# A change to a kernel

A Trainium2 kernel in raw Bass. Each change is traced through the code before it is run; then its result is given, and at the end why.

## The inputs

From the reference program:

~~~python
D_MODEL = 1024
BATCH = 1
SEQ = 256
DEPTH = 2
MLA_HEADS = 8
MLA_Q_RANK = 256
MLA_KV_RANK = 128
MLA_NOPE = 64
MLA_ROPE = 32
MLA_V = 64
ROPE_THETA = 10000.0
GDN_HEADS = 4
GDN_DK = 128
GDN_DV = 128
GDN_CONV = 4
GDN_CHUNK = 64
FOX_HEADS = 8
FOX_DH = 64
FOX_FORGET_BIAS_MEAN = 2.0
N_BRANCH = 3
BRANCH_W = 512
Q_BLOCK = 128
N_EXPERTS = 16
N_GROUPS = 4
TOP_K = 2
GROUP_SCORE_TOPK = 2
D_EXPERT = 512
DN_ALPHA = (2 * DEPTH) ** 0.25
DN_BETA = (8 * DEPTH) ** -0.25
EPS = 1e-6
GDN_QKV = GDN_HEADS * (2 * GDN_DK + GDN_DV)
FOX_QKV = 3 * FOX_HEADS * FOX_DH
IN_SPLITS = (MLA_Q_RANK, MLA_KV_RANK, MLA_ROPE,
             GDN_QKV, GDN_HEADS * GDN_DV, GDN_HEADS, GDN_HEADS,
             FOX_QKV, FOX_HEADS,
             N_BRANCH * D_MODEL)
D_IN = sum(IN_SPLITS)
kernel_name = "hybrid_mla_gdn_fox_grouped_moe_deepnorm"
~~~

The reference program's inputs, by name, type and shape:

~~~text
x: float32 [1, 256, 1024]
positions: int32 [1, 256]
w_in: float32 [2, 1024, 7088]
mla_q_norm: float32 [2, 256]
mla_w_uq: float32 [2, 256, 768]
mla_kv_norm: float32 [2, 128]
mla_w_ukv: float32 [2, 128, 1024]
gdn_conv: float32 [2, 4, 1536]
gdn_a_log: float32 [2, 4]
gdn_dt_bias: float32 [2, 4]
gdn_out_norm: float32 [2, 128]
fox_f_bias: float32 [2, 8]
w_branch: float32 [2, 3, 512, 1024]
w_out: float32 [2, 1024, 1024]
ln1_g: float32 [2, 1024]
ln1_b: float32 [2, 1024]
router_w: float32 [1024, 16]
router_bias: float32 [16]
exp_w_gate: float32 [2, 16, 1024, 512]
exp_w_up: float32 [2, 16, 1024, 512]
exp_w_down: float32 [2, 16, 512, 1024]
ln2_g: float32 [2, 1024]
ln2_b: float32 [2, 1024]
~~~

## The kernel

This version passes the check below. Parts that the changes do not touch are left out, as marked.

~~~python
from contextlib import ExitStack
import concourse.bass as bass
import numpy as np
from concourse import mybir
F32 = mybir.dt.float32
F32R = mybir.dt.float32r
I32 = mybir.dt.int32
ALU = mybir.AluOpType
ACT = mybir.ActivationFunctionType
AX = mybir.AxisListType
P = 128
D, T, L = 1024, 256, 2
TT = T // P
DK = D // P
Q_RANK, KV_RANK, ROPE, NOPE, HV = 256, 128, 32, 64, 64
H = 8
QH = NOPE + ROPE
FXH = 64 + 16
GH, GC = 4, 64
CONV = 4
E, F = 16, 512
CAP = 64
NB = 3
ALPHA = float((2 * L) ** 0.25)
EPS = 1e-6
MLA_SCALE, FOX_SCALE, GDN_SCALE = QH ** -0.5, 64 ** -0.5, 128 ** -0.5
NEG = -1e30
W_COLS = 520
LOADS = [("in", 0, 416), ("in", 416, 512), ("in", 928, 512), ("in", 1440, 512), ("in", 1952, 520),
         ("in", 2472, 512), ("in", 2984, 512), ("in", 3496, 520), ("uq", 0, 768), ("ukv", 0, 1024)]
# ... lines 31 to 33 left out
NSLOT = 3
PRE = len(LOADS)
assert PRE % NSLOT == 0
PAIRS = E // 2
USES = PRE // NSLOT + PAIRS
FREED = [USES, USES, USES + 1]
J_UQ, J_UKV, J_GATE, J_BR, J_OUT = 8, 9, 10, 16, 19
N_FRONT = 8
PIECES = []
for _j in list(range(N_FRONT)) + list(range(J_GATE, J_BR)):
    _n = LOADS[_j][2]
    PIECES += [(_j, c, P) for c in range(0, _n - _n % P, P)]
    PIECES += [(_j, _n - _n % P, _n % P)] if _n % P else []
PIECE = {(j, c): i for i, (j, c, n) in enumerate(PIECES)}
def hi_place(i):
    j, c, n = PIECES[i]
    if j < N_FRONT:
        return ("front", c // P) if n == P else ("small", 1)
    return "small", c // P % 2
HI_BEFORE = {}
for _i in range(len(PIECES)):
    HI_BEFORE[_i] = max((k for k in range(_i) if hi_place(k) == hi_place(_i)), default=None)
C_ID, C_TRIBD, C_ONES, C_ONESBD, C_TRI, C_LVL = 0, 128, 256, 384, 512, 640
LEVELS = (1, 2, 4, 8, 16, 32)
C_CAUS = C_LVL + 128 * len(LEVELS)
C_ROT = C_CAUS + 384
C_SLOT = C_ROT + 128
C_MISC = C_SLOT + CAP
C_END = C_MISC + 32
PR = 2 + 1 + 1 + CONV * 12
R_QN, R_KVN, R_ON, R_CONV = 0, 2, 3, 4
# ... lines 65 to 98 left out
PT_LAG = 3
# ... lines 100 to 135 left out
MIX = interleaved()
FRONT = [f"xa{i}" for i in range(4)] + ["cq", "ckv"] + [f"gp{i}" for i in range(6)] + ["gz0", "gz1", "abT"] + \
    ["fq0", "gab", "fq1", "fk0", "fk1", "crms", "fv0", "fv1", "fT"] + [f"mq{i}" for i in range(4)] + ["ff"] + \
    [f"mr{i}" for i in range(4)] + ["mkr"] + [f"mk{i}" for i in range(4)] + ["mv0", "mv1", "fF"]
BACK = [f"br{n}_{j}" for n in range(NB) for j in range(4)] + ["wo0_0", "wo1_0", "wo0_1", "xb0", "xb1", "wo1_1", "rt", "xb2", "xb3", "rp"]
NBANK = 8
FIXED = {"XG0": 0, "XG1": 1, "XT0": 0, "XT1": 1, "Y0": 4, "Y1": 5, "Y2": 6, "Y3": 7}
BANK_ORDER = FRONT + MIX + BACK
BANK, BEFORE = {}, [0] * NBANK
for _i, _name in enumerate(BANK_ORDER + list(FIXED)):
# ... lines 146 to 148 left out
PAIR = {"GU0": (2, 0), "HG0": (3, 0), "DN0": (3, 1), "GU1": (2, 1), "XG0": (0, 0), "XG1": (1, 0), "HG1": (3, 2),
        "XT0": (0, 1), "XT1": (1, 1), "DN1": (3, 3)}
PER_PAIR = [2, 2, 2, 4]
AFTER = [BEFORE[b] + PAIRS * (PER_PAIR[b] if b < 4 else 0) for b in range(NBANK)]
DENSE = {"G0": (0, 0), "U0": (1, 0), "G1": (2, 0), "U1": (3, 0), "HT0": (4, 0), "HT1": (5, 0),
         "D0_0": (6, 0), "D0_1": (7, 0), "D1_0": (6, 1), "D1_1": (7, 1)}
PER_DENSE = [1, 1, 1, 1, 1, 1, 2, 2]
EVENTS = """xh_ready hi_made lo_made hi_used rows_ready pad_zero conv_ready silu_ready crstd_ready cn_ready
small_neg small_ln gexp_ready small_ready beta_ready fext_ready mq_ready kr_turned kr_ready gsq_ready
grstd_ready qk_ready gb_ready bb_ready tok_diff tok_exp decay_diff decay_min decay_exp decay_ready qd_ready
y_first ct_ready osq_ready orstd_ready og_ready p_exp p_ready gates_sig merged_ready ln_var ln_rstd ln_scaled
ln_b_mult x_normed_a x_normed_b route_mask xt_hi_made xt_lo_made moe_zero g_made gw_made silu_gate
dense_done_sp lnp_loaded""".split()
def build(nc, x, positions, w_in, w_uq, w_ukv, w_branch, w_out, w_gate, w_up, w_down, router_w,
          param_rows, row_params, ln_params, consts, out):
    ctx = ExitStack()
    with ctx:
        def sb(name, shape, dt=F32):
            return ctx.enter_context(nc.sbuf_tensor(name, shape, dt))
        def sem(name):
            return ctx.enter_context(nc.semaphore(name))
        with nc.sbuf_tensor("W", [P, NSLOT, DK * W_COLS], F32) as W, nc.sbuf_tensor("xT", [P, DK, T], F32) as xT, \
                nc.sbuf_tensor("gate_lo", [P, 16, T], F32) as gate_lo:
            pass
        W_lo = sb("W_lo", [P, NSLOT, DK * W_COLS], F32R)
        xh = sb("xh", [P, DK, T], F32R)
        hi_front = sb("hi_front", [P, DK, 4 * P], F32R)
        cst = sb("cst", [P, C_END])
        x_tok = sb("x_tok", [P, TT, D])
        xl = sb("xl", [P, DK, T], F32R)
        w_hi = sb("w_hi", [P, 2, DK, P], F32R)
# ... lines 180 to 199 left out
        small = sb("small", [P, 6, TT, 16])
# ... lines 201 to 206 left out
        def carve(a, b):
            lo = carved[0]
            carved[0] += a * b
            return gdn_mem[:, lo:lo + a * b].rearrange("p (a b) -> p a b", b=b)
# ... lines 211 to 213 left out
        def slot_mem(s, rows, n):
            flat = W[:, s, 0:rows * n] if s < NSLOT else gdn_mem[:, (s - NSLOT) * DK * F:(s - NSLOT) * DK * F + rows * n]
            return flat.rearrange("p (k n) -> p k n", n=n)
# ... lines 217 to 222 left out
        LT, AT = gA[:, 0:8, :], gA[:, 8:16, :]
        RK, WT = gR[:, 0:8, :], gR[:, 8:16, :]
# ... lines 225 to 228 left out
        KD = cv[:, 4:8, :].rearrange("p a (b c) -> p (a b) c", c=P)
        RV = cv[:, 8:12, :].rearrange("p a (b c) -> p (a b) c", c=P)
# ... lines 231 to 236 left out
        oT = [o_mla, mk[:, 4:8, :], mv[:, :, :].rearrange("p t (a c) -> p (t a) c", c=T)]
# ... lines 238 to 249 left out
        G = hi_front[:, 7, 256:512].rearrange("p (t c) -> p t c", t=TT)
# ... lines 251 to 268 left out
        def level(n):
            return cst[:, C_LVL + P * n:C_LVL + P * n + P]
        def misc(i, lo=0, hi=P, n=1):
            return cst[lo:hi, C_MISC + i:C_MISC + i + n]
        bank = [ctx.enter_context(nc.psum_tensor(f"bank{i}", [P, 512], F32)) for i in range(NBANK)]
        filled = [sem(f"filled{i}") for i in range(NBANK)]
        drained = [sem(f"drained{i}") for i in range(NBANK)]
        ev = {name: sem(name) for name in EVENTS}
# ... lines 277 to 286 left out
        rope_chain, rope_in, rope_sin, rope_ready = sem("rope_chain"), sem("rope_in"), sem("rope_sin"), sem("rope_ready")
        dve_start = sem("dve_start")
        load_seen, turn_seen = sem("load_seen"), sem("turn_seen")
        over_known, over_seen = sem("over_known"), sem("over_seen")
        layer_done, layer_seen, layer_go, stored = sem("layer_done"), sem("layer_seen"), sem("layer_go"), sem("stored")
        def hi_half(i):
            kind, b = hi_place(i)
            n = PIECES[i][2]
            return hi_front[:, :, b * P:b * P + n] if kind == "front" else w_hi[:, b, :, 0:n]
        def piece_of_w(i):
            j, c, n = PIECES[i]
            return slot_mem(j % NSLOT, DK, LOADS[j][2])[:, :, c:c + n]
        def lo_half(i, cols=None):
            j, c, n = PIECES[i]
            return W_lo[:, j % NSLOT, 0:DK * LOADS[j][2]].rearrange("p (k n) -> p k n", k=DK)[:, :, c:c + (cols or n)]
        def view(name):
            return bank[BANK[name][0]]
        def claim(pe, name):
            b, k = BANK[name]
            if k:
                pe.wait_ge(drained[b], k)
            return bank[b]
        def full(name):
            return filled[BANK[name][0]]
        def free(name):
            return drained[BANK[name][0]]
        def arrived(eng, name):
            b, k = BANK[name]
            eng.wait_ge(filled[b], k + 1)
            return bank[b]
        def landed(eng, name):
            b, k = BANK[name]
            eng.wait_ge(drained[b], k + 1)
        def gate_tile(c):
            return gate_lo[:, c, :] if c < 16 else gate_hi[:, c - 16, :]
        def claim_p(pe, i, name):
            b, k = PAIR[name]
            pe.wait_ge(drained[b], i * PER_PAIR[b] + (BEFORE[b] + k))
            return bank[b]
        def arrived_p(eng, i, name):
            b, k = PAIR[name]
            eng.wait_ge(filled[b], i * PER_PAIR[b] + (BEFORE[b] + k + 1))
            return bank[b]
        def landed_p(eng, i, name):
            b, k = PAIR[name]
            eng.wait_ge(drained[b], i * PER_PAIR[b] + (BEFORE[b] + k + 1))
        def full_p(name):
            return filled[PAIR[name][0]]
        def free_p(name):
            return drained[PAIR[name][0]]
        def arrived_d(eng, e, name):
            b, k = DENSE[name]
            eng.wait_ge(filled[b], e * PER_DENSE[b] + (AFTER[b] + k + 1))
            return bank[b]
        def landed_d(eng, e, name):
            b, k = DENSE[name]
            eng.wait_ge(drained[b], e * PER_DENSE[b] + (AFTER[b] + k + 1))
        def overflow(eng, l):
            eng.wait_ge(over_known, l + 1)
            eng.sem_inc(over_seen, 1)
            return eng.value_load(over_flag[0:1, 0:1], min_val=0, max_val=1)
        block = ctx.enter_context(nc.Block())
        N_CONST = 5
# ... lines 350 to 378 left out
                def load_pair(i, first):
                    for odd in range(2):
                        for m, (wt, n) in enumerate(((w_gate, F), (w_up, F), (w_down, D))):
                            s = m if odd else m + NSLOT
                            src = wt[bass.ds(l * E + i * 2 + odd, 1), :, :].rearrange("e (k p) n -> p (e k) n", p=P)
                            if odd:
                                extra = m == 2 and not first
                                sp.wait_ge(w_free[s], l * FREED[m] + i + (PRE // NSLOT + 1 + extra))
                            else:
                                sp.wait_ge(w_free[s], l * PAIRS + i + 1)
                            sp.dma_start(slot_mem(s, src.shape[1], n), src).then_inc(w_loaded[s], 16)
# ... lines 390 to 406 left out
        def _(pe):
            def group(o, pairs, release=None):
                for i, (a, b) in enumerate(pairs):
                    mm = pe.matmul(o, a, b, start=i == 0, stop=i == len(pairs) - 1)
                    if i == 0 and release is not None:
                        mm.then_inc(w_free[release], 1)
                return mm
            def turn(o, src, release=None):
                mm = pe.transpose(o, src, ident)
                if release is not None:
                    mm.then_inc(w_free[release], 1)
                return mm
# ... lines 419 to 422 left out
            with pe.Fori(0, L) as l:
                def weights(j, n):
                    s = j % NSLOT
                    pe.wait_ge(w_loaded[s], l * (16 * USES) + 16 * (j // NSLOT + 1))
                    rows = {J_UQ: 2, J_UKV: 1}.get(j, 4 if J_BR <= j < J_OUT else DK)
                    return W[:, s, 0:rows * n].rearrange("p (k n) -> p k n", n=n)
                def turn_x(kind, first, only=None):
                    tiles = range(4) if only is None else (2 * only, 2 * only + 1)
                    for i in tiles:
                        t, k0 = i // 2, 4 * (i % 2)
                        o = claim(pe, f"{kind}{i}")
                        if kind == "xb":
                            pe.wait_ge(ev["x_normed_b" if i % 2 else "x_normed_a"], t + 1)
                        for k in range(k0, k0 + 4):
                            mm = turn(o[:, (k - k0) * P:(k - k0 + 1) * P], x_tok[:, t, k * P:(k + 1) * P],
                                      first if i == tiles[0] and k == 0 else None)
                        mm.then_inc(full(f"{kind}{i}"), 1)
                turn_x("xa", 2)
                pe.wait_ge(ev["xh_ready"], 4)
                def product(o, i, release=None):
                    hi, lo = hi_half(i), lo_half(i)
                    pe.wait_ge(ev["hi_made"], i + 1)
                    for k in range(DK):
                        mm = pe.matmul(o, hi[:, k, :], xh[:, k, :], start=k == 0, stop=False)
                        if k == 0 and release is not None:
                            mm.then_inc(w_free[release], 1)
                    if i == 0:
                        for b in range(4):
                            landed(pe, f"xa{b}")
                    for k in range(DK):
                        mm = pe.matmul(o, hi[:, k, :], xl[:, k, :], start=False, stop=False)
                    mm.then_inc(ev["hi_used"], 1)
                    pe.wait_ge(ev["lo_made"], i + 1)
                    for k in range(DK):
                        mm = pe.matmul(o, lo[:, k, :], xh[:, k, :], start=False, stop=k == DK - 1)
                    return mm
                def pair(name, i, release=None):
                    o = claim(pe, name)
                    product(o[:, 0:T], i, release)
                    product(o[:, T:2 * T], i + 1).then_inc(full(name), 1)
                pair("cq", 0)
                o = claim(pe, "ckv")
                product(o[:, 0:T], 2)
                product(o[0:ROPE, T:2 * T], 3).then_inc(full("ckv"), 1)
                for i in range(6):
                    j = 1 + i // 2
# ... lines 469 to 471 left out
                o = claim(pe, "abT")
                product(o[0:8, 0:T], PIECE[4, 512]).then_inc(full("abT"), 1)
                def turn_small(name, src, turned_from):
                    landed(pe, turned_from)
                    o = claim(pe, name)
                    for t in range(TT):
                        mm = pe.transpose(o[:, 8 * t:8 * t + 8], src[:, t * P:(t + 1) * P], cst[0:8, C_ID:C_ID + 8])
                    mm.then_inc(full(name), 1)
                pair("fq0", PIECE[5, 0], 4 % NSLOT)
                turn_small("gab", abT, "abT")
# ... lines 482 to 487 left out
                group(o[:, 0:T], [(ones, c_sq[:, 0, :]), (ones, c_sq[:, 1, :])], 6 % NSLOT)
                group(o[:, T:2 * T], [(ones, c_sq[:, 2, :])]).then_inc(full("crms"), 1)
                first = PIECE[7, 0]
                whi, wlo = hi_front, lo_half(first, 512)
                pe.wait_ge(ev["hi_made"], first + 4)
                for t in range(TT):
                    o = claim(pe, f"fv{t}")
# ... lines 495 to 498 left out
                    if t == 1:
                        mm.then_inc(ev["hi_used"], 4)
                    pe.wait_ge(ev["lo_made"], first + 4)
                    for k in range(DK):
                        mm = pe.matmul(o[:, :], xh[:, k, tok], wlo[:, k, :], start=False, stop=k == DK - 1)
                    mm.then_inc(full(f"fv{t}"), 1)
                o = claim(pe, "fT")
                product(o[0:8, 0:T], PIECE[7, 512]).then_inc(full("fT"), 1)
# ... lines 507 to 543 left out
                def step_pe(name):
# ... lines 545 to 680 left out
                    elif name.startswith("gr"):
                        i = int(name[2:])
                        pe.wait_ge(ev["osq_ready"], 1)
                        mm = pe.matmul(o[:, :], ones, EGC[:, 4 * i:4 * i + 4, :].rearrange("p a b -> p (a b)"),
                                       start=True, stop=True)
                    mm.then_inc(full(name), 1)
                for name in MIX:
                    step_pe(name)
                for n in range(NB):
                    j = J_BR + n
                    w = weights(j, 1024)
                    if n == 1:
                        pe.wait_ge(ev["og_ready"], 2)
                    else:
                        for a in range(H):
                            landed(pe, f"O{a + (H if n else 0)}")
                    for i in range(4):
                        o = claim(pe, f"br{n}_{i}")
                        for c in range(2):
                            m = 2 * i + c
                            mm = group(o[:, c * T:(c + 1) * T], [(w[:, k, m * P:(m + 1) * P], oT[n][:, k, :]) for k in range(4)],
                                       (j - 1) % NSLOT if m == 0 else None)
                        mm.then_inc(full(f"br{n}_{i}"), 1)
                pe.wait_ge(ev["merged_ready"], 4)
                def project_out(i, t, release):
                    w = weights(J_OUT + i, 512)
                    o = claim(pe, f"wo{i}_{t}")
                    group(o[:, :], [(merged[:, k, t * P:(t + 1) * P], w[:, k, :]) for k in range(DK)],
                          release).then_inc(full(f"wo{i}_{t}"), 1)
                def route(t):
                    for i in range(2):
                        landed(pe, f"xb{2 * t + i}")
                    return group(view("rt")[:, t * E:(t + 1) * E], [(xT[:, k, t * P:(t + 1) * P], rw[:, k, :]) for k in range(DK)])
# ... lines 714 to 720 left out
                turn_x("xb", (J_OUT + 1) % NSLOT, 1)
                route(1).then_inc(full("rt"), 1)
                pe.wait_ge(ev["route_mask"], 1)
                o = claim(pe, "rp")
                mask = rtt[:, 2, 0:2 * E]
                group(o[:, 0:E], [(tri, mask[:, 0:E])])
                group(o[:, E:2 * E], [(ones, mask[:, 0:E]), (tri, mask[:, E:2 * E])])
                group(o[:, 2 * E:3 * E], [(ones, mask[:, 0:E]), (ones, mask[:, E:2 * E])]).then_inc(full("rp"), 1)
                def gather(names, release=(None, None)):
                    for half, (o, done) in enumerate(names):
                        c = slice(512 * half, 512 * half + 512)
                        for t in range(TT):
                            mm = pe.matmul(o[:, :], G[:, t, :], xt_hi[:, t, c], start=t == 0, stop=False)
                            if t == 0 and release[half] is not None:
                                mm.then_inc(w_free[release[half]], 1)
                            mm = pe.matmul(o[:, :], G[:, t, :], xt_lo[:, t, c], start=False, stop=t == TT - 1)
                        mm.then_inc(done, 1)
                def turn_gathered(o, half):
                    for c in range(4):
                        mm = turn(o[:, c * P:(c + 1) * P], xg[:, 512 * half + c * P:512 * half + (c + 1) * P])
                    return mm
                def scatter(release=(None, None)):
                    done = []
                    for t in range(TT):
                        for half in range(2):
                            mm = pe.matmul(bank[4 + 2 * t + half][:, :], scat[:, t * P:(t + 1) * P],
                                           oe[:, 512 * half:512 * half + 512], start=False, stop=True, skip_group_check=True)
                            if t == 0 and release[half] is not None:
                                mm.then_inc(w_free[release[half]], 1)
                            done.append(mm)
                    return done
# ... lines 752 to 764 left out
                    def weights_e(m, rows, n):
                        if odd:
                            pe.wait_ge(w_loaded[m], l * (16 * USES) + i * 16 + 16 * (PRE // NSLOT + 1))
                        else:
                            pe.wait_ge(w_loaded[s0 + m], l * (16 * PAIRS) + i * 16 + 16)
                        return slot_mem(s0 + m, rows, n)
# ... lines 771 to 822 left out
                        def claim_d(name):
                            b, k = DENSE[name]
                            pe.wait_ge(drained[b], e * PER_DENSE[b] + (AFTER[b] + k))
                            return bank[b]
                        def weights_d(s, rows, n):
                            pe.wait_ge(dense_loaded[s], e * 16 + 16)
                            return W[:, s, 0:rows * n].rearrange("p (k n) -> p k n", n=n)
# ... lines 830 to 857 left out
        def rstd(t):
            return lnst[:, 4 * t + 2:4 * t + 3]
        def halves(ap, n=2):
            return ap.rearrange("p (a b) -> p a b", a=n)
        @block.scalar
        def _(act):
# ... lines 864 to 868 left out
            with act.Fori(0, L) as l:
                count = [0]
                def link(ins):
                    count[0] += 1
                    ins.then_inc(act_chain, 1)
                    act.wait_ge(act_chain, count[0])
                def turned(kind, i):
                    t, k0 = i // 2, 4 * (i % 2)
                    o = arrived(act, f"{kind}{i}")
                    act.activation(xT[:, k0:k0 + 4, t * P:(t + 1) * P], halves(o[:, :], 4), ACT.Copy).then_inc(free(f"{kind}{i}"), 1)
                def make_hi(*pieces):
                    for i in pieces:
                        j, c, n = PIECES[i]
                        if c == 0:
                            act.wait_ge(w_loaded[j % NSLOT], l * (16 * USES) + 16 * (j // NSLOT + 1))
                            act.sem_inc(load_seen, 1)
                        if HI_BEFORE[i] is not None:
                            act.wait_ge(ev["hi_used"], HI_BEFORE[i] + 1)
                        act.activation(hi_half(i), piece_of_w(i), ACT.Copy).then_inc(ev["hi_made"], 1)
                make_hi(0)
                for i in range(4):
                    t, k0 = i // 2, 4 * (i % 2)
                    o = arrived(act, f"xa{i}")
                    act.activation(xh[:, k0:k0 + 4, t * P:(t + 1) * P], halves(o[:, :], 4), ACT.Copy)\
                       .then_inc(ev["xh_ready"], 1)
                make_hi(1, 2, 3)
                o = arrived(act, "cq")
# ... lines 896 to 902 left out
                make_hi(PIECE[1, 2 * P], PIECE[1, 3 * P])
                act.wait_ge(ev["pad_zero"], 1)
                for i in range(6):
                    o = arrived(act, f"gp{i}")
                    act.activation(pre[:, 2 * i:2 * i + 2, 3:3 + T], halves(o[:, :]), ACT.Copy).then_inc(free(f"gp{i}"), 1)
                    first = PIECE[2 + i // 2, 2 * P * (i % 2)]
                    make_hi(first, first + 1)
# ... lines 910 to 914 left out
                o = arrived(act, "abT")
                act.activation(abT, o[0:8, 0:T], ACT.Copy).then_inc(free("abT"), 1)
                for kind, dst, scale, j in (("fq", fq, FOX_SCALE, 6), ("fk", fk, 1.0, 7)):
                    for i in range(2):
                        o = arrived(act, f"{kind}{i}")
                        for r in range(2):
                            ins = act.activation(dst[0:64, 4 * i + r:4 * i + r + 3:2, :], halves(o[64 * r:64 * r + 64, :]),
                                                 ACT.Copy, scale=scale)
                        ins.then_inc(free(f"{kind}{i}"), 1)
                        make_hi(PIECE[j, 2 * P * i], PIECE[j, 2 * P * i + P])
                make_hi(PIECE[7, 512])
                for i in range(3):
                    act.wait_ge(ev["conv_ready"], i + 1)
                    act.activation(cv[:, 4 * i:4 * i + 4, :], cv[:, 4 * i:4 * i + 4, :], ACT.Silu).then_inc(ev["silu_ready"], 1)
                act.preload_act_table_set("natural_log_exp_and_others")
                o = arrived(act, "crms")
                act.activation(c_rstd[:, 0, :], o[:, 0:T], ACT.Ln, scale=1.0 / Q_RANK, bias=eps)
                act.activation(c_rstd[:, 1, :], o[:, T:2 * T], ACT.Ln, scale=1.0 / KV_RANK, bias=eps).then_inc(free("crms"), 1)
                landed(act, "crms")
                act.activation(c_rstd[:, 0:2, :], c_rstd[:, 0:2, :], ACT.Exp, scale=-0.5).then_inc(ev["crstd_ready"], 1)
                for t in range(TT):
                    o = arrived(act, f"fv{t}")
# ... lines 937 to 958 left out
                def exps(a):
                    landed(act, f"S{a}")
                    for i, (lo, hi) in enumerate(((0, P), (P, P + T))):
                        ins = act.activation(sm[:, a % 4, lo:hi], sm[:, a % 4, lo:hi], ACT.Exp, scale=-1.0,
                                             bias=att[:, 0, 2 * a + i:2 * a + i + 1], accum_out=att[:, 1, 2 * a + i:2 * a + i + 1])
                    ins.then_inc(ev["p_exp"], 1)
                def step_act(name):
# ... lines 966 to 1003 left out
                    elif name.startswith("tx") or name.startswith("t1_"):
                        t = int(name[-1])
                        o = arrived(act, name)
                        dst = (X if name.startswith("tx") else T1)[:, 4 * t:4 * t + 4, :]
                        act.activation(dst, halves(o[:, :], 4), ACT.Copy).then_inc(free(name), 1)
                    elif name.startswith("wt"):
                        t = int(name[2:])
                        o = arrived(act, name)
                        act.activation(WT[:, 4 * t:4 * t + 4, :], halves(o[:, :], 4), ACT.Copy, scale=-1.0).then_inc(free(name), 1)
                    elif name.startswith("vn"):
                        r = 64 * (int(name[2:]) % 2)
                        o = arrived(act, name)
                        act.activation(vn[r:r + 64, :], o[r:r + 64, :], ACT.Copy).then_inc(free(name), 1)
                    elif name.startswith("gr"):
                        i = int(name[2:])
# ... lines 1019 to 1029 left out
                def row_exp(t):
                    act.wait_ge(ev["decay_diff"], t + 1)
                    o = arrived(act, f"gcb{t}")
                    act.activation(EGC[:, 4 * t:4 * t + 4, :], halves(o[:, :], 4), ACT.Exp).then_inc(free(f"gcb{t}"), 1)
                for name in MIX:
                    step_act(name)
                arrived(act, f"S{2 * H - 1}")
                act.dma_start(lnp[:, :, :], ln_params[bass.ds(l * 2, 1), :, :].rearrange("l a d -> (l a) d")
                              .partition_broadcast(P)).then_inc(ev["lnp_loaded"], 16)
                for n in range(NB):
                    g = gate_lo[:, 8 * n:8 * n + 8, :] if n < 2 else gate_hi
                    landed(act, f"gate{8 * n + 7}")
                    for i in range(2):
                        act.activation(g[:, 4 * i:4 * i + 4, :], g[:, 4 * i:4 * i + 4, :], ACT.Sigmoid).then_inc(ev["gates_sig"], 1)
                act.preload_act_table_set("natural_log_exp_and_others")
                def norm_rstd(which, t):
                    act.wait_ge(ev["ln_var"], 2 * which + t + 1)
                    link(act.activation(rstd(t), lnst[:, 4 * t + 1:4 * t + 2], ACT.Ln, bias=eps))
                    act.activation(rstd(t), rstd(t), ACT.Exp, scale=-0.5).then_inc(ev["ln_rstd"], 1)
                for t in range(TT):
# ... lines 1050 to 1055 left out
                    turned("xb", 2 * t)
                    act.activation(xt_hi[:, t, :], x_tok[:, t, :], ACT.Copy).then_inc(ev["xt_hi_made"], 1)
                o = arrived(act, "rt")
                act.activation(rtt[:, 0, 0:2 * E], o[:, 0:2 * E], ACT.Sigmoid).then_inc(free("rt"), 1)
                for half in range(2):
                    o = arrived(act, f"XG{half}")
                    act.activation(xg[:, 512 * half:512 * half + 512], o[:, :], ACT.Copy).then_inc(free(f"XG{half}"), 1)
                with act.Fori(0, PAIRS) as i:
                    for odd in range(2):
                        o = arrived_p(act, i, f"GU{odd}")
                        act.activation(hs[0:CAP, :], o[0:CAP, :], ACT.Silu).then_inc(ev["silu_gate"], 1)
                        if odd:
                            for half in range(2):
                                o = arrived_p(act, i, f"XG{half}")
                                act.activation(xg[:, 512 * half:512 * half + 512], o[:, :], ACT.Copy).then_inc(free_p(f"XG{half}"), 1)
                        o = arrived_p(act, i, f"HG{odd}")
                        dst = hT_scat if odd else hT_pair
                        act.activation(dst, o[:, 0:dst.shape[1]], ACT.Copy).then_inc(free_p(f"HG{odd}"), 1)
                with act.If(overflow(act, l)):
                    with act.Fori(0, E) as e:
# ... lines 1076 to 1080 left out
                        for t in range(TT):
                            o = arrived_d(act, e, f"HT{t}")
                            act.activation(hT[:, t, :, :], halves(o[:, :], 4), ACT.Copy).then_inc(drained[DENSE[f"HT{t}"][0]], 1)
                act.preload_act_table_set("natural_log_exp_and_others")
                for t in range(TT):
# ... lines 1086 to 1089 left out
        def _(dve):
# ... lines 1091 to 1095 left out
            def rope_link(ins):
                start[0] += 1
                ins.then_inc(dve_start, 1)
                dve.wait_ge(dve_start, start[0])
# ... lines 1100 to 1115 left out
            with dve.Fori(0, L) as l:
                count = [0]
                def link(ins):
                    count[0] += 1
                    ins.then_inc(dve_chain, 1)
                    dve.wait_ge(dve_chain, count[0])
                dve.tensor_copy(pc[:, :], pcols_all[:, bass.ds(l * PR, PR)])
                link(dve.tensor_copy(rl[:, :], rowb[:, bass.ds(l * 16, 16)]))
                dve.sem_inc(ev["rows_ready"], 1)
                def turned(kind, i):
                    t, k0 = i // 2, 4 * (i % 2)
                    o = arrived(dve, f"{kind}{i}")
                    dve.tensor_copy(xT[:, k0:k0 + 4, t * P:(t + 1) * P], halves(o[:, :], 4)).then_inc(free(f"{kind}{i}"), 1)
# ... lines 1129 to 1134 left out
                def make_lo(*pieces):
                    for i in pieces:
                        dve.wait_ge(ev["hi_made"], i + 1)
                        dve.tensor_tensor(lo_half(i), piece_of_w(i), hi_half(i).bitcast(F32), ALU.subtract).then_inc(ev["lo_made"], 1)
# ... lines 1139 to 1186 left out
                def spread(dst, cols, done):
                    dve.tensor_copy(dst.rearrange("p (t h) c -> p t h c", t=TT),
                                    small[:, 4, :, cols:cols + 4].unsqueeze(3).broadcast_to([P, TT, 4, P])).then_inc(ev[done], 1)
                spread(gB[:, :, :], 0, "gb_ready")
                def both(ap):
                    return ap[64:96, :].unsqueeze(1).broadcast_to([32, 2, T])
# ... lines 1193 to 1209 left out
                def rows4(ap):
                    return ap.unsqueeze(2).broadcast_to([P, 4, P])
                def masks4(ap, n=8):
                    return ap.unsqueeze(1).broadcast_to([P, n, P])
                def probabilities(a):
                    dve.wait_ge(ev["p_exp"], a + 1)
                    link(dve.reciprocal(att[:, 2, 2 * a:2 * a + 2], att[:, 1, 2 * a:2 * a + 2]))
                    for i, (lo, hi) in enumerate(((0, P), (P, P + T))):
                        ins = dve.tensor_scalar(sm[:, a % 4, lo:hi], sm[:, a % 4, lo:hi],
                                                att[:, 2, 2 * a + i:2 * a + i + 1], None, ALU.mult)
                    ins.then_inc(ev["p_ready"], 1)
                def step_dve(name):
# ... lines 1222 to 1303 left out
                    elif name[:3] in ("xd_", "yd_"):
# ... lines 1305 to 1307 left out
                        if name.startswith("xd_2_"):
                            landed(dve, f"tx{t}")
                        dve.tensor_tensor(dst, dst, halves(o[:, :], 4), ALU.subtract).then_inc(free(name), 1)
                    elif name.startswith("ot"):
                        n = int(name[2:])
# ... lines 1313 to 1325 left out
                    elif name == "gr1":
                        og = oT[1].rearrange("p h c -> p (h c)")
                        for i in range(2):
                            dve.wait_ge(ev["orstd_ready"], i + 1)
                            part = og[:, 512 * i:512 * i + 512]
                            link(dve.scalar_tensor_tensor(part, part, pc[:, R_ON:R_ON + 1],
                                                          DEC[:, 4 * i:4 * i + 4, :].rearrange("p a b -> p (a b)"), ALU.mult, ALU.mult))
                            dve.tensor_tensor(part, part, zs[:, 2 * i:2 * i + 2, :].rearrange("p a b -> p (a b)"), ALU.mult)\
                               .then_inc(ev["og_ready"], 1)
                for name in MIX:
                    step_dve(name)
                for n in range(NB):
                    for i in range(4):
                        dve.wait_ge(ev["gates_sig"], 2 * n + i // 2 + 1)
                        g = (gate_lo[:, 8 * n + 2 * i:8 * n + 2 * i + 2, :] if n < 2 else gate_hi[:, 2 * i:2 * i + 2, :])
                        o = arrived(dve, f"br{n}_{i}")
                        m = merged[:, 2 * i:2 * i + 2, :]
                        if n == 0:
                            dve.tensor_tensor(m, halves(o[:, :]), g, ALU.mult).then_inc(free(f"br{n}_{i}"), 1)
                        else:
                            dve.tensor_tensor(brtmp[:, i % 2, :], o[:, :], g.rearrange("p a b -> p (a b)"), ALU.mult)\
                               .then_inc(free(f"br{n}_{i}"), 1)
                            landed(dve, f"br{n}_{i}")
                            ins = dve.tensor_tensor(m, m, halves(brtmp[:, i % 2, :]), ALU.add)
# ... lines 1350 to 1355 left out
                def statistics(t, i):
                    ins = dve.bn_stats(bnst[:, t, i, :], res[:, t, 512 * i:512 * i + 512])
                    if i:
                        link(ins)
                        dve.bn_aggr(lnst[:, 4 * t:4 * t + 2], bnst[:, t, :, :].rearrange("p a b -> p (a b)")).then_inc(ev["ln_var"], 1)
                def norm(which, tiles):
                    dve.wait_ge(ev["lnp_loaded"], 16 * (which + 1))
                    for t in tiles:
                        dve.wait_ge(ev["ln_rstd"], 2 * which + t + 1)
                        a, b = res[:, t, 0:512], res[:, t, 512:D]
                        dve.tensor_scalar(b, b, lnst[:, 4 * t:4 * t + 1], rstd(t), ALU.subtract, ALU.mult).then_inc(ev["ln_scaled"], 1)
                        link(dve.tensor_scalar(a, a, lnst[:, 4 * t:4 * t + 1], rstd(t), ALU.subtract, ALU.mult))
                        link(dve.tensor_tensor(a, a, lnp[:, 0, 0:512], ALU.mult))
                        dve.tensor_tensor(x_tok[:, t, 0:512], a, lnp[:, 1, 0:512], ALU.add).then_inc(ev["x_normed_a"], 1)
                def mixed(i, t):
                    c = slice(512 * i, 512 * i + 512)
                    o = arrived(dve, f"wo{i}_{t}")
                    dve.scalar_tensor_tensor(res[:, t, c], x_tok[:, t, c], ALPHA, o[:, :], ALU.mult, ALU.add)\
                       .then_inc(free(f"wo{i}_{t}"), 1)
                    landed(dve, f"wo{i}_{t}")
                    statistics(t, i)
                def split_x(t):
                    dve.wait_ge(ev["xt_hi_made"], t + 1)
                    dve.tensor_tensor(xt_lo[:, t, :], x_tok[:, t, :], xt_hi[:, t, :].bitcast(F32), ALU.subtract)\
                       .then_inc(ev["xt_lo_made"], 1)
# ... lines 1381 to 1397 left out
                def best(values, n, limit, out_flag):
                    vj = values.rearrange("p (g e) -> p g e", e=4).unsqueeze(2).broadcast_to([P, n, 4, 4])
                    vi = values.rearrange("p (g e) -> p g e", e=4).unsqueeze(3).broadcast_to([P, n, 4, 4])
                    b1 = big[:, 0:16 * n].rearrange("p (g i j) -> p g i j", i=4, j=4)
                    b2 = big2[:, 0:16 * n].rearrange("p (g i j) -> p g i j", i=4, j=4)
                    dve.tensor_tensor(b1, vj, vi, ALU.is_gt)
                    link(dve.tensor_tensor(b2, vj, vi, ALU.is_equal))
                    b2r = big2[:, 0:16 * n].rearrange("p (g m) -> p g m", m=16)
                    link(dve.tensor_tensor(b2r, b2r, misc(12, n=16).unsqueeze(1).broadcast_to([P, n, 16]), ALU.mult))
                    link(dve.tensor_tensor(big[:, 0:16 * n], big[:, 0:16 * n], big2[:, 0:16 * n], ALU.add))
                    link(dve.tensor_reduce(tmp[:, 0:4 * n], big[:, 0:16 * n].rearrange("p (m j) -> p m j", j=4), AX.X, ALU.add))
                    link(dve.tensor_scalar(out_flag, tmp[:, 0:4 * n], limit - 0.5, None, ALU.is_lt))
# ... lines 1410 to 1430 left out
                def col(tile, t, e):
                    return tile[:, t, e:e + 1] if isinstance(e, int) else tile[:, t, bass.ds(e, 1)]
                def gather_matrix(e):
                    for t in range(TT):
                        for odd in range(2):
                            ins = dve.tensor_scalar(G[:, t, CAP * odd:CAP * odd + CAP], cst[:, C_SLOT:C_SLOT + CAP],
                                                    col(slot, t, e + odd), None, ALU.is_equal)
                    ins.then_inc(ev["g_made"], 1)
# ... lines 1439 to 1498 left out
        def _(pool):
            with pool.Fori(0, L) as l:
                pool.memset(pre[:, :, 0:3], 0.0).then_inc(ev["pad_zero"], 1)
                pool.wait_ge(ev["pad_zero"], 1)
                pool.wait_ge(ev["kr_turned"], 1)
                pool.tensor_copy(mk[64:96, :, :], kr[64:96, 1, :].unsqueeze(1).broadcast_to([32, H, T])).then_inc(ev["kr_ready"], 1)
# ... lines 1505 to 1525 left out
                        landed(pool, "gcb0")
                        landed(pool, "gcb1")
                        for t in range(TT):
                            q = cv[:, 0:4, t * P:(t + 1) * P]
                            ins = pool.tensor_tensor(q, q, EGC[:, 4 * t:4 * t + 4, :], ALU.mult)
                        ins.then_inc(ev["qd_ready"], 1)
                for which in range(2):
                    pool.wait_ge(ev["lnp_loaded"], 16 * (which + 1))
                    for t in range(TT):
                        b = res[:, t, 512:D]
                        pool.wait_ge(ev["ln_scaled"], 2 * which + t + 1)
                        pool.tensor_tensor(b, b, lnp[:, 0, 512:D], ALU.mult).then_inc(ev["ln_b_mult"], 1)
                        pool.wait_ge(ev["ln_b_mult"], 2 * which + t + 1)
# ... lines 1539 to 1544 left out
def kernel(x, positions, w_in, mla_q_norm, mla_w_uq, mla_kv_norm, mla_w_ukv, gdn_conv, gdn_a_log, gdn_dt_bias,
# ... lines 1546 to 1549 left out
    def arr(a):
        return np.ascontiguousarray(a)
# ... lines 1552 to 1567 left out
    args = {n: nc.dram_tensor(f"in_{n}", a.shape, mybir.dt.from_np(a.dtype), kind="ExternalInput").ap() for n, a in arrays.items()}
    o = nc.dram_tensor("out", (T, D), F32, kind="ExternalOutput").ap()
# ... lines 1570 to 1573 left out
~~~

## The check

Each version is built for the chip and then run in the instruction-level simulator with its race detector on. The run must end, and the outputs must be finite and agree with the reference within bounds. A version can fail by a data race, a semaphore race, a deadlock, NaN or inf, wrong values, a read of memory that it has not written, or a refusal by the build. The simulator fills memory that was never written with NaN and refuses most reads of bytes that still belong to an earlier tile.

## Change 1, to the kernel above

~~~diff
--- before.py
+++ after.py
@@ -21,6 +21,7 @@
 E, F = 16, 512
 CAP = 64
 NB = 3
+BK = 512 // P
 ALPHA = float((2 * L) ** 0.25)
 EPS = 1e-6
 MLA_SCALE, FOX_SCALE, GDN_SCALE = QH ** -0.5, 64 ** -0.5, 128 ** -0.5
@@ -39,20 +40,26 @@
 FREED = [USES, USES, USES + 1]
 J_UQ, J_UKV, J_GATE, J_BR, J_OUT = 8, 9, 10, 16, 19
 N_FRONT = 8
+def w_cols(j):
+    return LOADS[j][2]
+def w_rows(j):
+    return BK if J_BR <= j < J_OUT else DK
 PIECES = []
-for _j in list(range(N_FRONT)) + list(range(J_GATE, J_BR)):
-    _n = LOADS[_j][2]
+for _j in list(range(N_FRONT)) + list(range(J_GATE, J_OUT)):
+    _n = w_cols(_j)
     PIECES += [(_j, c, P) for c in range(0, _n - _n % P, P)]
     PIECES += [(_j, _n - _n % P, _n % P)] if _n % P else []
 PIECE = {(j, c): i for i, (j, c, n) in enumerate(PIECES)}
 def hi_place(i):
     j, c, n = PIECES[i]
-    if j < N_FRONT:
-        return ("front", c // P) if n == P else ("small", 1)
-    return "small", c // P % 2
+    if j < N_FRONT and n == P:
+        return {f"front{c // P}"}
+    if j < J_BR:
+        return {0, 1} if j >= N_FRONT and c // P % 2 == 0 else {2, 3}
+    return {c // P % 4}
 HI_BEFORE = {}
 for _i in range(len(PIECES)):
-    HI_BEFORE[_i] = max((k for k in range(_i) if hi_place(k) == hi_place(_i)), default=None)
+    HI_BEFORE[_i] = max((k for k in range(_i) if hi_place(k) & hi_place(_i)), default=None)
 C_ID, C_TRIBD, C_ONES, C_ONESBD, C_TRI, C_LVL = 0, 128, 256, 384, 512, 640
 LEVELS = (1, 2, 4, 8, 16, 32)
 C_CAUS = C_LVL + 128 * len(LEVELS)
@@ -153,7 +160,7 @@
 DENSE = {"G0": (0, 0), "U0": (1, 0), "G1": (2, 0), "U1": (3, 0), "HT0": (4, 0), "HT1": (5, 0),
          "D0_0": (6, 0), "D0_1": (7, 0), "D1_0": (6, 1), "D1_1": (7, 1)}
 PER_DENSE = [1, 1, 1, 1, 1, 1, 2, 2]
-EVENTS = """xh_ready hi_made lo_made hi_used rows_ready pad_zero conv_ready silu_ready crstd_ready cn_ready
+EVENTS = """oh_made o_mla_lo ol_made xh_ready hi_made lo_made hi_used rows_ready pad_zero conv_ready silu_ready crstd_ready cn_ready
 small_neg small_ln gexp_ready small_ready beta_ready fext_ready mq_ready kr_turned kr_ready gsq_ready
 grstd_ready qk_ready gb_ready bb_ready tok_diff tok_exp decay_diff decay_min decay_exp decay_ready qd_ready
 y_first ct_ready osq_ready orstd_ready og_ready p_exp p_ready gates_sig merged_ready ln_var ln_rstd ln_scaled
@@ -290,15 +297,20 @@
         over_known, over_seen = sem("over_known"), sem("over_seen")
         layer_done, layer_seen, layer_go, stored = sem("layer_done"), sem("layer_seen"), sem("layer_go"), sem("stored")
         def hi_half(i):
-            kind, b = hi_place(i)
-            n = PIECES[i][2]
-            return hi_front[:, :, b * P:b * P + n] if kind == "front" else w_hi[:, b, :, 0:n]
+            j, c, n = PIECES[i]
+            place = hi_place(i)
+            if j < N_FRONT and n == P:
+                return hi_front[:, :, c:c + n]
+            q = min(place)
+            return w_hi[:, q // 2, 4 * (q % 2):4 * (q % 2) + w_rows(j), 0:n]
         def piece_of_w(i):
             j, c, n = PIECES[i]
-            return slot_mem(j % NSLOT, DK, LOADS[j][2])[:, :, c:c + n]
+            return slot_mem(j % NSLOT, w_rows(j), w_cols(j))[:, :, c:c + n]
         def lo_half(i, cols=None):
             j, c, n = PIECES[i]
-            return W_lo[:, j % NSLOT, 0:DK * LOADS[j][2]].rearrange("p (k n) -> p k n", k=DK)[:, :, c:c + (cols or n)]
+            return W_lo[:, j % NSLOT, 0:w_rows(j) * w_cols(j)].rearrange("p (k n) -> p k n", k=w_rows(j))[:, :, c:c + (cols or n)]
+        def branch_halves(n):
+            return xh[:, BK * (n % 2):BK * (n % 2) + BK, :], xl[:, BK * (n % 2):BK * (n % 2) + BK, :]
         def view(name):
             return bank[BANK[name][0]]
         def claim(pe, name):
@@ -440,21 +452,27 @@
                 turn_x("xa", 2)
                 pe.wait_ge(ev["xh_ready"], 4)
                 def product(o, i, release=None):
+                    j, c, _ = PIECES[i]
                     hi, lo = hi_half(i), lo_half(i)
+                    a_hi, a_lo = branch_halves(j - J_BR) if j >= J_BR else (xh, xl)
                     pe.wait_ge(ev["hi_made"], i + 1)
-                    for k in range(DK):
-                        mm = pe.matmul(o, hi[:, k, :], xh[:, k, :], start=k == 0, stop=False)
+                    for k in range(w_rows(j)):
+                        mm = pe.matmul(o, hi[:, k, :], a_hi[:, k, :], start=k == 0, stop=False)
                         if k == 0 and release is not None:
                             mm.then_inc(w_free[release], 1)
                     if i == 0:
                         for b in range(4):
                             landed(pe, f"xa{b}")
-                    for k in range(DK):
-                        mm = pe.matmul(o, hi[:, k, :], xl[:, k, :], start=False, stop=False)
+                    elif j == J_BR and c == 0:
+                        pe.wait_ge(ev["o_mla_lo"], 1)
+                    elif j > J_BR and c == 0:
+                        pe.wait_ge(ev["ol_made"], j - J_BR)
+                    for k in range(w_rows(j)):
+                        mm = pe.matmul(o, hi[:, k, :], a_lo[:, k, :], start=False, stop=False)
                     mm.then_inc(ev["hi_used"], 1)
                     pe.wait_ge(ev["lo_made"], i + 1)
-                    for k in range(DK):
-                        mm = pe.matmul(o, lo[:, k, :], xh[:, k, :], start=False, stop=k == DK - 1)
+                    for k in range(w_rows(j)):
+                        mm = pe.matmul(o, lo[:, k, :], a_hi[:, k, :], start=False, stop=k == w_rows(j) - 1)
                     return mm
                 def pair(name, i, release=None):
                     o = claim(pe, name)
@@ -687,20 +705,9 @@
                 for name in MIX:
                     step_pe(name)
                 for n in range(NB):
-                    j = J_BR + n
-                    w = weights(j, 1024)
-                    if n == 1:
-                        pe.wait_ge(ev["og_ready"], 2)
-                    else:
-                        for a in range(H):
-                            landed(pe, f"O{a + (H if n else 0)}")
+                    pe.wait_ge(ev["oh_made"], n + 1)
                     for i in range(4):
-                        o = claim(pe, f"br{n}_{i}")
-                        for c in range(2):
-                            m = 2 * i + c
-                            mm = group(o[:, c * T:(c + 1) * T], [(w[:, k, m * P:(m + 1) * P], oT[n][:, k, :]) for k in range(4)],
-                                       (j - 1) % NSLOT if m == 0 else None)
-                        mm.then_inc(full(f"br{n}_{i}"), 1)
+                        pair(f"br{n}_{i}", PIECE[J_BR + n, 2 * P * i], (J_BR + n - 1) % NSLOT if i == 0 else None)
                 pe.wait_ge(ev["merged_ready"], 4)
                 def project_out(i, t, release):
                     w = weights(J_OUT + i, 512)
@@ -1036,11 +1043,34 @@
                 arrived(act, f"S{2 * H - 1}")
                 act.dma_start(lnp[:, :, :], ln_params[bass.ds(l * 2, 1), :, :].rearrange("l a d -> (l a) d")
                               .partition_broadcast(P)).then_inc(ev["lnp_loaded"], 16)
-                for n in range(NB):
+                def output_hi(n):
+                    if n == 0:
+                        arrived(act, "gate23")
+                    elif n == 2:
+                        arrived(act, "br0_3")
+                    if n == 1:
+                        act.wait_ge(ev["og_ready"], 2)
+                    else:
+                        for a in range(H):
+                            landed(act, f"O{a + (H if n else 0)}")
+                    act.activation(branch_halves(n)[0], oT[n][:, :, :], ACT.Copy).then_inc(ev["oh_made"], 1)
+                def sigmoid(n, i):
                     g = gate_lo[:, 8 * n:8 * n + 8, :] if n < 2 else gate_hi
                     landed(act, f"gate{8 * n + 7}")
-                    for i in range(2):
-                        act.activation(g[:, 4 * i:4 * i + 4, :], g[:, 4 * i:4 * i + 4, :], ACT.Sigmoid).then_inc(ev["gates_sig"], 1)
+                    act.activation(g[:, 4 * i:4 * i + 4, :], g[:, 4 * i:4 * i + 4, :], ACT.Sigmoid).then_inc(ev["gates_sig"], 1)
+                output_hi(0)
+                first = PIECE[J_BR, 0]
+                make_hi(*range(first, first + 4))
+                sigmoid(0, 0)
+                sigmoid(0, 1)
+                for n in range(NB):
+                    for m in range(8):
+                        if first + 8 * n + m + 4 < len(PIECES):
+                            make_hi(first + 8 * n + m + 4)
+                        if n + 1 < NB and m in (1, 3):
+                            sigmoid(n + 1, m // 2)
+                        if n + 1 < NB and m == 5:
+                            output_hi(n + 1)
                 act.preload_act_table_set("natural_log_exp_and_others")
                 def norm_rstd(which, t):
                     act.wait_ge(ev["ln_var"], 2 * which + t + 1)
@@ -1334,8 +1364,16 @@
                                .then_inc(ev["og_ready"], 1)
                 for name in MIX:
                     step_dve(name)
+                dve.wait_ge(ev["oh_made"], 1)
+                dve.tensor_tensor(branch_halves(0)[1], oT[0][:, :, :], branch_halves(0)[0].bitcast(F32), ALU.subtract)\
+                   .then_inc(ev["o_mla_lo"], 1)
+                first = PIECE[J_BR, 0]
+                make_lo(*range(first, first + 4))
                 for n in range(NB):
                     for i in range(4):
+                        if n or i:
+                            ahead = first + 8 * n + 2 * i + 2
+                            make_lo(*range(ahead, min(ahead + 2, len(PIECES))))
                         dve.wait_ge(ev["gates_sig"], 2 * n + i // 2 + 1)
                         g = (gate_lo[:, 8 * n + 2 * i:8 * n + 2 * i + 2, :] if n < 2 else gate_hi[:, 2 * i:2 * i + 2, :])
                         o = arrived(dve, f"br{n}_{i}")
@@ -1529,6 +1567,10 @@
                             q = cv[:, 0:4, t * P:(t + 1) * P]
                             ins = pool.tensor_tensor(q, q, EGC[:, 4 * t:4 * t + 4, :], ALU.mult)
                         ins.then_inc(ev["qd_ready"], 1)
+                for n in (1, 2):
+                    pool.wait_ge(ev["oh_made"], n + 1)
+                    pool.tensor_tensor(branch_halves(n)[1], oT[n][:, :, :], branch_halves(n)[0].bitcast(F32), ALU.subtract)\
+                        .then_inc(ev["ol_made"], 1)
                 for which in range(2):
                     pool.wait_ge(ev["lnp_loaded"], 16 * (which + 1))
                     for t in range(TT):
~~~

### Trace

1. The hunks in order.
 - `BK = 512 // P` is 4.
 - `w_cols` and `w_rows` are added; `PIECES` now also covers j=16..18, and `hi_place` returns sets of places.
 - `EVENTS` gains `oh_made`, `o_mla_lo` and `ol_made`.
 - `hi_half`, `piece_of_w` and `lo_half` take row counts. `branch_halves` reuses halves of `xh` and `xl`.
 - PE `product` takes 4 or 8 rows. The branch block becomes `pair` calls, and its weight wait, `og_ready` wait and O waits go.
 - ACT gains `output_hi` and `sigmoid`, with branch `make_hi` calls interleaved.
 - DVE gains the low half of branch 0 and `make_lo` two pieces ahead.
 - Pool gains the low halves of branches 1 and 2.

2. Places in `w_hi` [P,2,8,128]. An even gate piece has {0,1}: min 0 gives `w_hi[:,0,0:8]`. An odd one has {2,3}: min 2 gives `w_hi[:,1,0:8]`. A small front piece has {2,3}, index 1 as before. Branch quarters 0..3 give (0,0:4), (0,4:8), (1,0:4), (1,4:8). Does a branch piece overwrite a gate half in use? `hi_place(k) & hi_place(_i)` finds the last even gate piece for quarters 0 and 1 and the last odd one for 2 and 3. From the fifth branch piece on, the predecessor is four earlier. `act.wait_ge(ev["hi_used"], HI_BEFORE[i] + 1)` covers each, since PE raises `hi_used` in piece order.

3. Aliasing. `W`, `xT` and `gate_lo` are opened in a `with` that only passes, so `W_lo`, `xh` and `hi_front`, allocated next with the same sizes (49920, 8192 and 16384 bytes a partition), appear to lie on the same bytes. The low half is then made in place. For a branch, `slot_mem(.., 4, 1024)` and the `lo_half` view both place (k, c) at k*1024+c; 4096 elements fit 4160. DVE waits `hi_made` of the piece before it overwrites it, so ACT has read the raw weights. Pieces have disjoint columns. In-place subtraction at identical addresses reads each element before replacing it.

4. Is a slot reloaded while PE still reads the low half? The release for branch n is on slot (16+n-1)%3: 0, 1, 2, on the first matmul of its first piece. Earlier PE matmuls, including the last `lo` reads of load j-1, complete first, as the Trainium skill's TensorE page states that matmuls complete in program order. The old block released the same slots at the same counts, so `FREED` stays right.

5. PE no longer waits for `w_loaded` in the branches. ACT does, when c==0: j=16 is slot 1, value 16*6; j=17 slot 2; j=18 slot 0. PE reads only halves behind `hi_made` and `lo_made`. This closes. The same code adds three `load_seen` increments per layer, 17 instead of 14. Whether any engine waits on that semaphore cannot be told from the printed lines, so no finding can rest on it.

6. Does ACT's write to `xh` meet gate products? `output_hi(0)` does `arrived(act, "gate23")`, the last gate tile, and every prior PE read of `xh` and `xl` has ended by its completion. Branch 1 takes rows 4..7, free at the same point. Branch 2 returns to rows 0..3 and first does `arrived(act, "br0_3")`, after all branch 0 reads. The xT alias is written only by `turned("xb", ..)`, after transposes that PE issues behind the branches.

7. Low halves. DVE writes `xl[:,0:4]` after `oh_made` 1; PE waits `o_mla_lo` before its first `a_lo` matmul. Pool writes rows 4..7 after `oh_made` 2 and rows 0..3 after 3; PE waits `ol_made` at 1 and 2. The second Pool write follows br0_3 through ACT. Pool and DVE operands lie in SBUF, [128,4,256] on each side, legal for both engines.

8. Do the removed PE waits leave `oT` unguarded? `output_hi` holds the same waits: O0..O7, `og_ready` 2, O8..O15. DVE and Pool follow `oh_made`. Any later overwrite that followed PE now follows the readers too, since PE waits for their outputs.

9. Hand run for deadlock. ACT: output 0, pieces +0..+3, sigmoids 1 and 2. DVE: low half 0, `make_lo` +0..+3, then br0_0. PE uses +0 and raises `hi_used` before it waits for `lo_made`, so ACT makes +4. At n=0, i=1, DVE makes lows +4,+5; i=2 takes +6,+7; i=3 takes +8,+9. ACT at m=4 makes +8 from load 17, freed at the first product of load 15. At m=5 it makes +9, then output 1; `og_ready` was raised inside DVE's `MIX`.

10. Middle trip: n=1, i=0, DVE wants hi +10, which needs `hi_used` of +6. PE needs only highs +6 and lows up to +5 for that, both made. It then waits `gates_sig` 3, raised at ACT n=0, m=1. At i=3 it wants +16,+17; ACT makes them at n=1, m=4 and 5, from load 18, freed by the first product of branch 0. Output 2 waits for br0_3 and for O8..O15, all long past.

11. Last trips: ACT stops at +23 (n=2, m=3) by the length test. DVE at n=2, i=2 makes +22,+23; at i=3 the range starts at +24 = `len(PIECES)` and is empty. `gates_sig` 6 is raised at n=1, m=3. No cycle is met.

12. Does a second `start` in one bank harm the first region? The PSUM page warns that it clears bits of the whole bank. The first region's chain has ended with its `stop` before the second begins, and only bits are cleared, so the values stay.

13. Same-semaphore waits: `oh_made` is raised by ACT alone, `ol_made` by Pool alone, `o_mla_lo` by DVE alone, one value per step. The reset of events is in lines left out, but the new names sit in `EVENTS` beside the others and join the same dict.

14. Values: hi·hi, hi·lo and lo·hi are summed over 4 rows, the scheme of the gates. `merged`, `brtmp` and `o_mla` are defined in lines left out; whether one overlays `xl` or `w_hi` cannot be read, and no printed line shows it.

15. Forecast: no fault follows from the printed code. The riskiest access is ACT's rewrite of `xh[:,0:4]` for branch 2, closed by `arrived(act, "br0_3")`. What doubt remains lies with any hidden `load_seen` waits and with the overlays. A pass is expected.

Verdict before the run: it passes the check (chance of passing: 76 in 100).

### Result

The version failed with a data race.

~~~text
RaceCondition: Single-core race (core 0)
WRITE(w_hi) without proper synchronization with prior op READ(w_hi) which is DVE instruction #337, but this WRITE is only synchronized with DVE instructions through #336.
Prior Instruction I-4607 : DVE TensorTensor wait:S[hi_made]>=59 out=[dt.float32r@W_lo_set+4160:[[12480, 128], [1024, 4], [1, 128]]] in=[dt.float32@W_set+4160:[[12480, 128], [1024, 4], [1, 128]], dt.float32@w_hi_set:[[2048, 128], [1, 512]]] op=AluOpType.subtract  update:S[lo_made]++1
Current Instruction I-3831 : ACT Activation wait:S[hi_used]>=59 out=[dt.float32r@w_hi_set:[[2048, 128], [1, 512]]] in=[dt.float32@W_set+4672:[[12480, 128], [1024, 4], [1, 128]], 0, 1, 0] func=ActivationFunctionType.Copy  update:S[hi_made]++1
~~~

## Trying a fix

The message pairs a DVE read of `w_hi` (instruction #337, waiting `hi_made` 59) with an ACT write waiting `hi_used` 59. Piece 58 is `PIECE[J_BR, 0]`; the write is piece 62, column 512 of the same load, also in quarter 0. `HI_BEFORE[62]` is 58. `product` raises `hi_used` after its `a_lo` matmuls, before waiting for `lo_made`, so the count covers PE reads only, while `make_lo` may still read the half. The return of `{c // P % 4}`, with `make_hi` running four pieces ahead, exposes this. ACT must also wait for the predecessor's `lo_made`. Placed in `make_hi`, that serves every quarter and the earlier pieces, and `hi_used` stays where it is in `product` and the `fv` block.

~~~diff
--- before.py
+++ after.py
@@ -892,4 +892,5 @@
                         if HI_BEFORE[i] is not None:
                             act.wait_ge(ev["hi_used"], HI_BEFORE[i] + 1)
+                            act.wait_ge(ev["lo_made"], HI_BEFORE[i] + 1)
                         act.activation(hi_half(i), piece_of_w(i), ACT.Copy).then_inc(ev["hi_made"], 1)
                 make_hi(0)
~~~

Piece 62 now follows both readers of piece 58, and later branch pieces likewise. The new risk is a cycle: piece 66 needs low half 62, which DVE makes at n=0, i=1 after `br0_0`; piece 70 needs 66, made at i=3 after `br0_2`. Both rest on earlier highs only. Front and gate orders passed before, so their lows should already precede. Hidden overlays and any hidden `load_seen` waits remain the main doubt. Chance of passing: 74 in 100.

The patched version passed the check.

The pass confirms that the added wait cures the race and that no cycle follows; the patched version was not run on a chip. Printed front calls behind `arrived` needed no new wait where the product before them is printed too; other products and the gate calls are left out, so for them "should already precede" rests on the earlier pass. "Both rest on earlier highs only" is false: `br0_0` and `br0_2` also need earlier lows and `gates_sig` 1 and 2.

## Why change 1 failed

By the code, a place in `w_hi` has two readers, PE matmuls and DVE's `make_lo`; its next writer must follow both. Before, for the small piece of load 7, `arrived(act, "abT")` gave that order: the bank fills after `product` waits `lo_made`.

The fault could show on a chip too: the Trainium skill's architecture page calls unsynced access a real hazard. A late DVE would subtract piece 62's high half from piece 58's weights (not run).

The trace in hindsight. Step 2 went wrong: "`act.wait_ge(ev["hi_used"], HI_BEFORE[i] + 1)` covers each, since PE raises `hi_used` in piece order." It took PE for the sole reader of a high half. Step 3 used DVE's subtraction to clear the in-place write to `W`, without its read of `w_hi`. Step 9 even wrote that PE "raises `hi_used` before it waits for `lo_made`, so ACT makes +4", which is the unordered pair, and used it only against deadlock. Step 15's "no fault follows from the printed code" is therefore false: the lines that make the race are all printed.

Pieces +0..+3 still have cover through `arrived(act, "gate23")`, provided that the gate body, which is left out, fills its banks by `product`; from +4 on the new loop has no such arrival before each piece, and the patched version supplies the order there by `lo_made`.

To carry over. When a change adds or moves a refill of a staging buffer, list every engine that reads the old contents and check that the refill is ordered, directly or through other waits, after each one, not only after the engine whose "used" semaphore is named.
